# A change to a kernel

A Trainium2 kernel in raw Bass for eight cores. Each change is traced through the code before it is run; then its result is given, and at the end why.

## The inputs

From the reference program:

~~~python
D_MODEL = 2048
BATCH = 8
SEQ = 2048
DEPTH = 1
DEC_BATCH = 16
DEC_SEQ = 2048
PAST_LEN = 128
D_MIX = 2048
ATTN_HEADS = 8
ATTN_KV_HEADS = 2
ATTN_HEAD_DIM = 128
ATTN_WIDTH = ATTN_HEADS * ATTN_HEAD_DIM
KV_WIDTH = ATTN_KV_HEADS * ATTN_HEAD_DIM
MLSTM_HEADS = 4
MLSTM_QK_DIM = 128
MLSTM_V_DIM = 256
MLSTM_QK_WIDTH = MLSTM_HEADS * MLSTM_QK_DIM
MLSTM_WIDTH = MLSTM_HEADS * MLSTM_V_DIM
N_GATE_COLS = 4 * MLSTM_HEADS
GRID_W = 64
ROPE_THETA = 10000.0
Q_BLOCK = 128
CHUNK = 128
EPS = 1e-6
IN_SPLITS = (ATTN_WIDTH, KV_WIDTH, KV_WIDTH, ATTN_WIDTH,
             MLSTM_QK_WIDTH, MLSTM_QK_WIDTH, MLSTM_WIDTH, MLSTM_WIDTH, MLSTM_WIDTH,
             N_GATE_COLS)
D_IN_PROJ = ATTN_WIDTH + 2 * KV_WIDTH + ATTN_WIDTH + 2 * MLSTM_QK_WIDTH + 3 * MLSTM_WIDTH + N_GATE_COLS
kernel_name = "hymba_attn_mlstm_bidir_encoder"
def setup_inputs(seed: int = 0) -> dict:
    key = jax.random.key(seed)
    ks = jax.random.split(key, 9)
    x_prompt = jax.random.normal(ks[0], (BATCH, SEQ, D_MODEL), jnp.float32)
    x_sample = jax.random.normal(ks[1], (DEC_BATCH, DEC_SEQ, D_MODEL), jnp.float32)
    norm_g = 1.0 + 0.02 * jax.random.normal(ks[2], (DEPTH, D_MODEL), jnp.float32)
    w_in = jax.random.normal(ks[3], (DEPTH, D_MODEL, D_IN_PROJ), jnp.float32) * (D_MODEL ** -0.5)
    fb = jnp.linspace(3.0, 6.0, MLSTM_HEADS, dtype=jnp.float32)
    zb = jnp.zeros((MLSTM_HEADS,), jnp.float32)
    gate_base = jnp.concatenate([zb, fb, zb, fb])
    b_gates = gate_base[None, :] + 0.1 * jax.random.normal(ks[4], (DEPTH, N_GATE_COLS), jnp.float32)
    q_norm_g = 1.0 + 0.02 * jax.random.normal(ks[5], (DEPTH, ATTN_HEAD_DIM), jnp.float32)
    k_norm_g = 1.0 + 0.02 * jax.random.normal(ks[6], (DEPTH, ATTN_HEAD_DIM), jnp.float32)
    mlstm_norm_g = 1.0 + 0.02 * jax.random.normal(ks[7], (DEPTH, MLSTM_WIDTH), jnp.float32)
    w_out = jax.random.normal(ks[8], (DEPTH, D_MIX, D_MODEL), jnp.float32) * (D_MIX ** -0.5)
    return {"x_prompt": x_prompt, "x_sample": x_sample, "norm_g": norm_g, "w_in": w_in,
            "b_gates": b_gates, "q_norm_g": q_norm_g, "k_norm_g": k_norm_g,
            "mlstm_norm_g": mlstm_norm_g, "w_out": w_out}
~~~

## The kernel

This version passes the check below. Parts that the changes do not touch are left out, as marked.

~~~python
import numpy as np
from contextlib import ExitStack
import ml_dtypes
import concourse.bass as bass
import concourse.mybir as mybir
from concourse.bass_utils import run_bass_kernel_spmd
F32 = mybir.dt.float32
BF16 = mybir.dt.bfloat16
ALU = mybir.AluOpType
AF = mybir.ActivationFunctionType
AX = mybir.AxisListType
D = 2048
SEQ = 2048
NT = SEQ // 128
KC = D // 128
# ... lines 16 to 33 left out
    for nm, (src, cols) in W_TILES.items():
# ... lines 35 to 68 left out
def build_program(nseq=SEQ_PER_CORE):
    nc = bass.Bass("TRN2", target_bir_lowering=False)
    def din(name, shape, dt=F32):
        return nc.dram_tensor(name, shape, dt, kind="ExternalInput").ap()
# ... lines 73 to 84 left out
    y = nc.dram_tensor("y", [nseq, SEQ, D], F32, kind="ExternalOutput").ap()
    wd = {nm: nc.dram_tensor("wd_" + nm, [128, KC, n], BF16, kind="Internal").ap() for nm, n in wcols.items() if nm != 'G'}
    xnd = nc.dram_tensor("xnd", [SEQ, D], BF16, kind="Internal").ap()
    with ExitStack() as es:
        pe, act, dve, pool, sp = nc.tensor, nc.scalar, nc.vector, nc.gpsimd, nc.sync
        def sb(name, shape, dt):
# ... lines 91 to 97 stand in the diff
        cb = sb("cb", [128, 384], BF16)
        ccol = sb("ccol", [128, 1], F32)
        gcol = sb("gcol", [128, KC], F32)
        gqk = sb("gqk", [128, 3, 128], F32)
        biasb = sb("biasb", [128, 16], F32)
        Wg = sb("Wg", [128, KC, 32], BF16)
# ... lines 104 to 113 left out
        def bank(i):
            return PP[i // 2][:, 512 * (i % 2):512 * (i % 2) + 512]
        def bankb(i):
            return PP[i // 2].bitcast(BF16)[:, 1024 * (i % 2):1024 * (i % 2) + 1024]
        def csl(c):
            return slice(c * 128, (c + 1) * 128)
        mixflat = mixT[:, :, :].rearrange("p k t -> p (k t)")
        arflat = arena[:, :]
        def carve(region, off, shape, dt):
            n = int(np.prod(shape[1:]))
            nb = n * (4 if dt == F32 else 2)
            base, size = (arflat, ARENA) if region == 'ar' else (mixflat, 65536)
            assert off % 4 == 0 and off + nb <= size, (region, off, nb)
            v = base[:, off // 2:(off + nb) // 2]
            if dt == F32:
                v = v.bitcast(F32)
            if len(shape) == 3:
                v = v.rearrange("p (a b) -> p a b", a=shape[1])
            return v
        xin = [carve('ar', 8192 * i, [128, D], F32) for i in range(3)] + [carve('mx', 8192 * i, [128, D], F32) for i in range(2)]
# ... lines 134 to 140 stand in the diff
        NPT = 6
        PT = [carve('ar', o, [128, 1024], BF16) for o in (0, 2048, 4096, 6144, 24576, 26624)]
        zb = [carve('ar', 12352 + 1024 * i, [128, 256], F32) for i in range(8)]
        zp = [carve('mx', o + 1024 * i, [128, 256], F32) for o in (20480, 53248) for i in range(4)]
        zpair = [carve('mx', o, [128, 512], F32) for o in (20480, 22528, 53248, 55296)]
        obf = [carve('ar', o, [128, 4, 128], BF16) for o in (28672, 29696, 22528, 23552)]
# ... lines 147 to 163 left out
        Csb = carve('ar', 8224, [128, NT - 1, 257], BF16)
        kxf = carve('ar', 16128, [128, NT - 1, 128], BF16)
        kxb = [carve('ar', 19968 + 256 * i, [128, 128], BF16) for i in range(4)]
        Pm = [[carve('ar', 20992 + 512 * i + 256 * d, [128, 128], BF16) for d in range(2)] for i in range(2)]
        Csf = [carve('ar', 22016 + 768 * i, [128, 257], BF16) for i in range(2)]
        ob = [carve('ar', 23552 + 512 * i, [128, 256], BF16) for i in range(2)]
# ... lines 170 to 176 stand in the diff
        w_ = {nm: sem("w_" + nm) for nm in wcols if nm != 'G'}
# ... lines 178 to 184 stand in the diff
        ld_res = [sem("ld_res%d" % i) for i in range(4)]
        st_y = [sem("st_y%d" % i) for i in range(4)]
        p_xt, p_q, p_qx, p_z, p_sc, p_pv, p_pa, p_g = (sem("p_" + n) for n in ("xt", "q", "qx", "z", "sc", "pv", "pa", "g"))
        p_qk, p_c0, p_v, p_kx, p_st, p_fr, p_nu, p_oz, p_ot, p_o = (sem("p_" + n) for n in ("qk", "c0", "v", "kx", "st", "fr", "nu", "oz", "ot", "o"))
        a_ss, a_xs, a_qs, a_th, a_ex, a_g, a_mq, a_v, a_h, a_oz, a_os, a_mx = (
            sem("a_" + n) for n in ("ss", "xs", "qs", "th", "ex", "g", "mq", "v", "h", "oz", "os", "mx"))
        d_rl, d_xs, d_hT, d_xg, d_t1, d_rq, d_ta, d_qx, d_z, d_r4, d_n4, d_r5, d_n5 = (
            sem("d_" + n) for n in ("rl", "xs", "hT", "xg", "t1", "rq", "ta", "qx", "z", "r4", "n4", "r5", "n5"))
        d_g, d_mk, d_kx, d_ub, d_pm, d_uf, d_mx, d_dn, d_hr, d_h, d_so, d_sz, d_rm, d_ob, d_y, d_hX, d_w = (
            sem("d_" + n) for n in ("g", "mk", "kx", "ub", "pm", "uf", "mx", "dn", "hr", "h", "so", "sz", "rm", "ob", "y", "hX", "w"))
        g_rs, g_t2, g_rq, g_qr, g_two, g_one, g_csb, g_csf, g_rm, g_w = (
            sem("g_" + n) for n in ("rs", "t2", "rq", "qr", "two", "one", "csb", "csf", "rm", "w"))
        def vq(s, p, T):
            return 64 * s + 16 * p + T + 1
        def vz(s, p, T):
            return 64 * s + 16 * p + T + 1
        def vt(s, t):
            return 256 * s + t + 1
# ... lines 203 to 210 left out
        def vh(s, h, c):
            return 64 * s + 16 * h + c + 1
# ... lines 213 to 216 left out
        def vst(s, h, c):
            return 60 * s + 15 * h + 16 - c
# ... lines 219 to 238 left out
        def wslot(nm, s):
            i, c0, c1 = slot(nm, s)
            return WR[i][:, :, c0:c1]
# ... lines 242 to 293 left out
        def at(s, t, kind):
            return [(p, T, b) for k, p, T, b in ready.get((s, t), []) if k == kind]
# ... lines 296 to 301 left out
        def block_of(t):
            return t // 8 - 1 if t % 8 == 0 and t >= 8 else None
        G1, G2, G3, GT = 205, 209, 213, 192
# ... lines 305 to 314 stand in the diff
            ring = {6: None, 7: None}
            def x_transpose(T):
                for half in range(2):
                    if half == 0:
                        pe.wait_ge(a_xs, vp(0, T))
                    else:
                        pe.wait_ge(d_xs, vp(0, T))
                    if T > 0:
                        pe.wait_ge(d_hT, 2 * T - 1 + half)
# ... lines 324 to 326 left out
            def q_unit(s, p, T, b):
                nh = nheads(p)
                ncol = 512 if nh == 3 else 256
                W = wslot(qname(p), s)
                if T == 0:
                    pe.wait_ge(weights_in(qname(p), s), vw(qname(p), s))
                if p == 0:
                    if s == 0:
                        pe.wait_ge(d_hT, 2 * T + 2)
                    elif T == 0:
                        pe.wait_ge(d_hX, 16 * s)
                        pe.wait_ge(d_y, 64 * s)
# ... lines 339 to 345 stand in the diff
            def z_unit(s, p, T, b, half=0):
                W = wslot('Z%d' % p, s)
# ... lines 348 to 354 stand in the diff
                    yield
            def q_transpose(s, T):
                tp = bankb(2)[:, 0:384].rearrange("p (h e) -> p h e", h=3)
                pe.wait_ge(g_qr, vq(s, 0, T))
# ... lines 359 to 411 left out
            def values(s, t):
# ... lines 413 to 429 left out
                m.then_inc(p_pv, 1)
            def gate_products(s, t):
                pg = bank(7)
                if 2 <= t - GT < 10:
                    i = t - GT - 2
                    if i == 0:
                        pe.wait_ge(g_w, 1)
                        pe.wait_ge(wp_['G'], 16)
                        was, pw, iw = ring[7]
                        if was == 'A':
                            pe.wait_ge(a_qs, vq(s, pw, iw))
                        else:
# ... lines 442 to 448 stand in the diff
                elif t == G1:
                    pe.wait_ge(d_g, vg(s, 1))
                    pe.wait_ge(c_f, 16 * s + 16)
                    for c in range(4):
                        m = pe.matmul(pg[:, csl(c)], Gsb[:, csl(c)], cfT[:, 0, :], start=True, stop=True)
                    m.then_inc(p_g, 1)
                elif t == G2:
# ... lines 456 to 460 left out
                    pe.matmul(pg[:, csl(3)], gt["gi"].rearrange("p t c -> p (t c)"), cfT[:, 0, :], start=True, stop=True).then_inc(p_g, 1)
                elif t == G3:
                    pe.wait_ge(d_g, vg(s, 13))
                    pe.matmul(pg[:, csl(0)], cfT[:, 1, :], diag, start=True, stop=True).then_inc(p_g, 1)
# ... lines 465 to 501 left out
            def out_transpose(s, h, c):
# ... lines 503 to 506 left out
                else:
                    pe.wait_ge(d_ub, vst(s, h, 1))
# ... lines 509 to 511 left out
            def states(s, h):
                W = wslot('QKV%d' % h, s)
                pe.wait_ge(weights_in('QKV%d' % h, s), vw('QKV%d' % h, s))
                for tb in (3, 2, 1, 0):
                    for which in range(2):
                        b = 1 - which
                        if tb < 3:
                            if which == 0:
# ... lines 520 to 522 left out
                        elif h == 0:
                            pe.wait_ge(a_ex, vt(s, 255))
# ... lines 525 to 531 stand in the diff
                    for c in range(4 * tb + 3, 4 * tb - 1, -1):
                        i = 15 - c
                        if c == 0:
                            pe.wait_ge(a_v, vh(s, h, 13))
                            pe.wait_ge(a_mq, 16 * s + 4 * h + 4)
                            pe.matmul(bank(7)[:, 0:128], kTm[:, csl(0)], qTm[:, csl(0)], start=True, stop=True).then_inc(p_c0, 1)
                        b = (6, 7, 2, 3)[i % 4]
                        if i >= 4:
                            pe.wait_ge(a_v, vh(s, h, i - 4))
                        elif h == 0:
                            pe.wait_ge(d_z, vz(s, 3, 15))
                            pe.wait_ge(d_g, vg(s, 14))
                        else:
# ... lines 545 to 551 stand in the diff
                        elif h > 0:
                            pe.wait_ge(d_uf, vu(s, h - 1, 14))
# ... lines 554 to 556 left out
                        pe.transpose(bankb(4)[:, 0:128], kTm[:, csl(c)], identb).then_inc(p_kx, 1)
                        if c + 2 < NT:
# ... lines 559 to 564 stand in the diff
                pe.matmul(bank(4)[:, 0:128], kTm[:, csl(c)], qTm[:, csl(c)], start=True, stop=True)
                pe.matmul(bank(4)[:, 128:385], kxf[:, c - 1, :], vext[:, c - 1, :], start=True, stop=True).then_inc(p_fr, 1)
            def numer(s, h, c):
                i = c % 2
                pe.wait_ge(d_pm, vh(s, h, c))
                if c >= 2:
                    pe.wait_ge(d_h, vh(s, h, c - 2))
                else:
                    pe.wait_ge(a_v, vh(s, h, 15))
                if c > 0:
                    pe.wait_ge(g_csf, vu(s, h, c - 1))
                else:
                    pe.wait_ge(g_csb, vst(s, h, 1))
# ... lines 578 to 584 left out
            def outputs(s, h):
                W = wslot('OZ%d' % h, s)
                pe.wait_ge(weights_in('OZ%d' % h, s), vw('OZ%d' % h, s))
                for c in range(NT):
                    b = 6 + c % 2
                    if 0 < c < NT - 1:
                        front(s, h, c + 1)
                    if c > 0:
# ... lines 593 to 608 stand in the diff
                        numer(s, h, 0)
            def project(s):
                for k in range(64):
                    nb, T = divmod(k, NT)
                    W = wslot('OUT%d' % nb, s)
                    if T == 0:
                        pe.wait_ge(weights_in('OUT%d' % nb, s), vw('OUT%d' % nb, s))
                    if k == 0:
                        for i in range(4):
                            pe.wait_ge(ld_mx[i], 128 * (s + 1))
# ... lines 619 to 637 left out
        def scalar_program():
            def x_square(s, T, src, junk):
                b = T % 2
                if s == 0:
                    act.wait_ge(ld_x[T % 5], 16 * (T // 5 + 1))
# ... lines 643 to 655 stand in the diff
            def x_scale(s, T, src, dst):
                b = T % 2
                act.wait_ge(g_rs, vp(s, T))
                act.wait_ge(a_ss, vp(s, T))
                act.activation(dst[:, 0:1024], src[:, 0:1024], AF.Copy, scale=st[:, 4 + b:5 + b]).then_inc(a_xs, 1)
            def q_square(s, p, T, b):
# ... lines 662 to 664 left out
                act.wait_ge(d_xg, vq(s, p, T))
                if vq(s, p, T) > 2:
                    act.wait_ge(d_rq, vq(s, p, T) - 2)
# ... lines 668 to 680 left out
            def z_tanh(s, p, T, b):
                act.wait_ge(p_z, vz(s, p, T))
                if T >= 8 and not early(s, p, T - 8):
                    act.wait_ge(d_n5, vb(s, 8 * p + 2 * (T // 4) - 3))
                elif T < 8 and p > 0:
                    act.wait_ge(d_n5, vb(s, 8 * p + 2 * (T // 4) - 3))
                act.activation(zt(s, p, T), bank(b)[:, 0:256], AF.Tanh, scale=0.5).then_inc(a_th, 1)
            def early_tanh(T):
                act.wait_ge(p_z, vz(0, 0, T + 1))
                act.activation(zpair[T // 2], bank(6 + T // 2 % 2), AF.Tanh, scale=0.5).then_inc(a_th, 2)
            def first_pass(s):
# ... lines 692 to 697 left out
                for T in range(NT):
                    if s == 0 and T + 2 < NT:
                        x_scale(0, T + 2, xin[(T + 2) % 5], xn0[(T + 2) % 3])
                    if s == 0 and T + 3 < NT:
                        x_square(0, T + 3, xin[(T + 3) % 5], xn0[T % 3])
                    if s == 0 and T in (8, 12):
# ... lines 704 to 709 stand in the diff
                    if 0 <= t < 256:
                        act.wait_ge(p_sc, vt(s, t))
# ... lines 712 to 722 stand in the diff
                        act.wait_ge(a_g, 5 * s + 1)
                        act.activation(lf, lf, AF.Ln, bias=1.0).then_inc(a_g, 1)
# ... lines 725 to 731 left out
                        act.wait_ge(d_g, vg(s, 32))
                        act.activation(thr[:, :, :].rearrange("p t c -> p (t c)"), tA, AF.Exp, scale=-1.0).then_inc(a_g, 1)
# ... lines 734 to 762 stand in the diff
                        i = (c - 1) % 2
                        act.wait_ge(d_so, vh(s, h, c - 1))
# ... lines 765 to 779 left out
                    if c < NT:
                        i = c % 2
                        act.wait_ge(p_oz, vh(s, h, c))
# ... lines 783 to 793 left out
        def vector_program():
            def x_var(s, T):
                b = T % 2
                dve.wait_ge(a_ss, vp(s, T))
                if vp(s, T) > 2:
                    dve.wait_ge(g_rs, vp(s, T) - 2)
                dve.tensor_scalar(st[:, 2 + b:3 + b], st[:, b:b + 1], 1.0 / D, EPS, ALU.mult, ALU.add).then_inc(d_rl, 1)
            def x_scale(s, T, src, dst):
                b = T % 2
                dve.wait_ge(g_rs, vp(s, T))
                dve.wait_ge(a_ss, vp(s, T))
                dve.tensor_scalar(dst[:, 1024:2048], src[:, 1024:2048], st[:, 4 + b:5 + b], None, ALU.mult).then_inc(d_xs, 1)
            def x_evict(T):
# ... lines 807 to 813 stand in the diff
                dve.wait_ge(p_q, vq(s, p, T))
                if vq(s, p, T) > 2:
                    dve.wait_ge(g_t2, vq(s, p, T) - 2)
                    dve.wait_ge(d_t1, vq(s, p, T) - 2)
                dve.tensor_tensor(xg[r][:, 0:nh, :], bank(b)[:, 0:nh * 128].rearrange("p (h e) -> p h e", h=nh), gqk[:, 0:nh, :],
                                  ALU.mult).then_inc(d_xg, 1)
            def q_cos(s, p, T):
                nh, r = nheads(p), T % 2
                dve.wait_ge(d_xg, vq(s, p, T))
                dve.wait_ge(ld_rope[r], vrope(s, p, T))
                if vq(s, p, T) > 2:
                    dve.wait_ge(g_qr, vq(s, p, T) - 2)
                dve.tensor_tensor(t1[r][:, 0:nh, :], xg[r][:, 0:nh, :], tab[r][:, 0:1, :].to_broadcast([128, nh, 128]),
                                  ALU.mult).then_inc(d_t1, 1)
            def q_sum(s, p, T):
                nh, r = nheads(p), T % 2
                dve.wait_ge(a_qs, vq(s, p, T))
                if vq(s, p, T) > 2:
                    dve.wait_ge(g_rq, vq(s, p, T) - 2)
                dve.tensor_scalar(st[:, 24 + 4 * r:24 + 4 * r + nh], st[:, 8 + 4 * r:8 + 4 * r + nh], 1.0 / 128, EPS,
                                  ALU.mult, ALU.add).then_inc(d_rq, 1)
# ... lines 835 to 895 left out
            def gate_steps(s, t):
                gi, lf, bb, gbc, imx, Mx, tA = (gt[n] for n in gnames)
                pg = bank(7)
# ... lines 899 to 959 left out
            def attention(s):
                for t in range(-1, 258):
# ... lines 962 to 982 left out
                    for p, T, b in at(s, t, 'Z'):
# ... lines 984 to 986 left out
                        block_end(s, block_of(t - 1))
            def state_b(s, h, c):
# ... lines 989 to 994 stand in the diff
                else:
                    dve.wait_ge(g_csb, vst(s, h, c + 1))
                    dve.wait_ge(d_ub, vst(s, h, c + 1))
                    dve.scalar_tensor_tensor(Ub, Ub, lam[:, c, 4 + h:5 + h], pd, ALU.mult, ALU.add).then_inc(d_ub, 1)
            def masks(s, h, c, src):
                for d in range(2):
                    v = dve.scalar_tensor_tensor(Pm[c % 2][d], src, eX[:, c, 4 * d + h:4 * d + h + 1], maskb[d], ALU.mult, ALU.mult)
                v.then_inc(d_pm, 1)
            def pre_var(s, h, tb, place):
                T = pre(s, h, tb, place)
                if T is not None:
                    x_var(s + 1, T)
# ... lines 1007 to 1017 stand in the diff
                        i = 15 - c
                        if c == 0:
                            dve.wait_ge(p_c0, 4 * s + h + 1)
                            masks(s, h, 0, bank(7)[:, 0:128])
                        tp = bankb(4)[:, 0:128]
                        dve.wait_ge(p_kx, vh(s, h, i))
                        if c < NT - 4:
                            dve.wait_ge(p_st, vst(s, h, c + 4))
                        if c > 0:
                            v = dve.tensor_scalar(kxb[c % 4], tp, eXl[:, c, 4 + h:5 + h], None, ALU.mult)
                        if c < NT - 1:
                            v = dve.tensor_scalar(kxf[:, c, :], tp, eXl[:, c, h:h + 1], None, ALU.mult)
# ... lines 1030 to 1035 stand in the diff
                            pre_scale(s, h, tb, 1)
                state_b(s, h, 1)
            def state_f(s, h, c):
                pd = bank(4)[:, 128:385]
# ... lines 1040 to 1043 left out
                else:
                    dve.wait_ge(d_uf, vu(s, h, c - 1))
                    dve.scalar_tensor_tensor(Uf, Uf, lam[:, c, h:h + 1], pd, ALU.mult, ALU.add).then_inc(d_uf, 1)
            def outputs(s, h):
                for c in range(NT + 1):
# ... lines 1049 to 1075 left out
                    if c > 0:
                        i = (c - 1) % 2
                        dve.wait_ge(a_os, vh(s, h, c - 1))
                        dve.tensor_scalar(st[:, 66 + i:67 + i], st[:, 64 + i:65 + i], 1.0 / 64, 16.0 * EPS, ALU.mult, ALU.add).then_inc(d_rm, 1)
                    if c < NT:
# ... lines 1081 to 1083 left out
                        dve.scalar_tensor_tensor(hA[i], PP[i][:, 512:768], st[:, 61 + 12 * i:62 + 12 * i], hA[i], ALU.mult, ALU.add).then_inc(d_h, 1)
                    if c > 0:
# ... lines 1086 to 1088 left out
                        dve.scalar_tensor_tensor(ob[i], soz[i][:, 0:256], st[:, 68 + i:69 + i], soz[i][:, 256:512],
                                                 ALU.mult, ALU.mult).then_inc(d_ob, 1)
            def project(s):
                for k in range(64):
                    b = k % 4
                    dve.wait_ge(p_o, 64 * s + k + 1)
                    dve.wait_ge(ld_res[b], 16 * (16 * s + k // 4 + 1))
                    if 16 * s + k // 4 > 0:
                        dve.wait_ge(st_y[b], 16 * (16 * s + k // 4))
# ... lines 1098 to 1105 stand in the diff
                attention(s)
                for h in range(4):
                    states(s, h)
                    outputs(s, h)
                project(s)
        def gpsimd_program():
            def x_root(s, T):
                b = T % 2
                pool.wait_ge(d_rl, vp(s, T))
                if vp(s, T) > 2:
                    pool.wait_ge(a_xs, vp(s, T) - 2)
                    pool.wait_ge(d_xs, vp(s, T) - 2)
                pool.tensor_tensor(st[:, 4 + b:5 + b], st[:, 2 + b:3 + b], nhalf, ALU.pow).then_inc(g_rs, 1)
            def q_sin(s, p, T):
                nh, r = nheads(p), T % 2
                xrot = xg[r][:, 0:nh, :].rearrange("p h (r f e) -> p (h r) f e", r=2, f=2)[:, :, ::-1, :]
                pool.wait_ge(d_xg, vq(s, p, T))
                pool.wait_ge(ld_rope[r], vrope(s, p, T))
                if vq(s, p, T) > 2:
                    pool.wait_ge(d_ta, vq(s, p, T) - 2)
# ... lines 1126 to 1138 left out
            def load(nm):
                pool.dma_start(out=wslot(nm, 0), in_=wsrc[nm]).then_inc(wp_[nm], 16)
            def saved(nm):
                if nseq > 1:
                    pool.wait_ge(w_[nm], 16)
            def first_pass(s):
# ... lines 1145 to 1150 left out
                for T in range(NT):
                    if s == 0 and T + 3 < NT:
                        x_root(0, T + 3)
                    if s == 0 and T == 3:
                        pool.wait_ge(g_w, 1)
                        pool.dma_start(out=Wg[:, :, 0:16], in_=wsrc['G']).then_inc(wp_['G'], 16)
                    q_sin(s, 0, T)
                    q_root(s, 0, T)
            def loads(t):
                if t == 12:
                    pool.wait_ge(p_q, vq(0, 0, 15))
                    saved('AB0')
                    load('AB2')
# ... lines 1164 to 1174 stand in the diff
                if t == 64 + 53:
                    pool.wait_ge(p_q, vq(0, 2, 15))
# ... lines 1177 to 1183 stand in the diff
                    load('QKV0')
            def attention(s):
                for t in range(-1, 260):
# ... lines 1187 to 1192 left out
                    if t == 2:
                        pool.wait_ge(p_sc, vt(s, 0))
# ... lines 1195 to 1203 left out
            def keep_state_b(s, h, c):
                pool.wait_ge(d_ub, vst(s, h, c))
                pool.tensor_copy(Csb[:, c - 1, :], Ub).then_inc(g_csb, 1)
            def states(s, h):
                if h == 0:
                    pool.wait_ge(p_pv, vt(s, 255))
                    pool.memset(vext[:, :, 256:257], 1.0).then_inc(g_one, 1)
                if s == 0:
                    if h == 0:
                        pool.wait_ge(p_z, vz(0, 3, 15))
                        saved('A3')
                        saved('Z3')
                    else:
                        pool.wait_ge(p_oz, vh(0, h - 1, 15))
                        saved('OZ%d' % (h - 1))
# ... lines 1219 to 1228 stand in the diff
            def outputs(s, h):
                pool.wait_ge(ld_mx[2], 128 * (s + 1))
                if s == 0 and h < 3:
                    pool.wait_ge(p_v, vh(0, h, 15))
                    saved('QKV%d' % h)
                    load('QKV%d' % (h + 1))
                for c in range(NT + 1):
                    if c + 1 < NT:
# ... lines 1237 to 1245 left out
            pool.memset(Wg[:, :, :], 0.0).then_inc(g_w, 1)
# ... lines 1247 to 1257 left out
        def sync_program():
# ... lines 1259 to 1280 left out
            def load(nm, s):
                sp.dma_start(out=wslot(nm, s), in_=wd[nm]).then_inc(w_[nm], 16)
            def save(nm):
                if nseq > 1:
                    sp.wait_ge(wp_[nm], 16)
                    sp.dma_start(out=wd[nm], in_=wslot(nm, 0)).then_inc(w_[nm], 16)
            def first_pass(s):
                if s == 0:
                    sp.dma_start(out=ccol[:], in_=c_col[:]).then_inc(c_a, 16)
                    sp.dma_start(out=cb[:], in_=c_bf[:]).then_inc(c_a, 16)
                    sp.dma_start(out=gcol[:], in_=norm_g[:]).then_inc(c_a, 16)
# ... lines 1292 to 1300 left out
                    sp.wait_ge(wp_['AB0'], 16)
                    for T in range(3, 7):
                        x_load(T)
                else:
                    sp.wait_ge(p_o, 64 * s)
                    load('Z0', s)
                    load('A1', s)
                for T in range(NT):
# ... lines 1309 to 1335 stand in the diff
                sp.dma_start(out=mixT[:, 2 * p + hh, 512 * qb:512 * qb + 512].rearrange("p (q e) -> p q e", q=4),
                             in_=obf[b % 4].rearrange("p q e -> p (q e)"), transpose=True).then_inc(ld_mx[b % 4], 16)
            def attention(s):
                for t in range(-1, 260):
# ... lines 1340 to 1345 left out
                    for p, T, b in at(s, t - 2, 'A'):
                        if t - 2 >= 0:
                            rope_after(s, p, T)
                    for p, T, b in at(s, t - 3, 'A'):
                        if t - 3 >= 0:
# ... lines 1351 to 1378 stand in the diff
                        sp.wait_ge(p_z, vz(s, 3, 15))
                    else:
                        sp.wait_ge(p_oz, vh(s, h - 1, 15))
                    load('OZ%d' % h, s)
                elif h > 0:
# ... lines 1384 to 1389 left out
            def outputs(s, h):
                if h == 3:
                    sp.wait_ge(p_v, vh(s, 3, 15))
                    sp.wait_ge(wp_['OUT0'], 16)
                    if s == 0 and nseq > 1:
                        sp.wait_ge(w_['QKV3'], 16)
                    load('OUT0', s)
                elif s > 0:
                    sp.wait_ge(p_v, vh(s, h, 15))
# ... lines 1399 to 1404 stand in the diff
            def project(s):
                sp.wait_ge(p_oz, vh(s, 3, 15))
                sp.wait_ge(wp_['OUT1'], 16)
                if s == 0 and nseq > 1:
                    sp.wait_ge(w_['OZ3'], 16)
# ... lines 1410 to 1415 left out
                for k in range(64):
                    nb, T = divmod(k, NT)
                    if T == 0 and nb in (1, 2):
                        sp.wait_ge(p_o, 64 * s + k)
                        sp.wait_ge(wp_['OUT%d' % (nb + 1)], 16)
                        load('OUT%d' % (nb + 1), s)
# ... lines 1422 to 1432 stand in the diff
                        sp.dma_start(out=tab[1], in_=c_rope[1]).then_inc(ld_rope[1], 16)
                    sp.wait_ge(d_y, 64 * s + k + 1)
                    sp.dma_start(out=y[s, csl(T), 512 * nb:512 * nb + 512], in_=ysb[k % 4]).then_inc(st_y[k % 4], 16)
# ... lines 1436 to 1444 left out
            for b in range(4):
                sp.wait_ge(st_y[b], 256 * nseq)
# ... lines 1447 to 1482 left out
~~~

## The check

Each version is built for the chip and then run in the instruction-level simulator with its race detector on. The run must end, and the outputs must be finite and agree with the reference within bounds. A version can fail by a data race, a semaphore race, a deadlock, NaN or inf, wrong values, a read of memory that it has not written, or a refusal by the build. The simulator fills memory that was never written with NaN and refuses most reads of bytes that still belong to an earlier tile. The race detector takes semaphore waits and drains, with what follows from them, as order. Queue order serves between TensorE's matmuls and transposes, except in the row-tile case below; on another engine it does not order a compute instruction's write after an earlier compute instruction's read, whatever the distance. It also counts as data races, when nothing orders them, two engines on one PSUM bank and 32-partition quadrant, reads included; two matmuls from different row tiles of one tiling mode into one bank and quadrant; and two Pool instructions in which different Q7 cores both read or both write the same 16 partitions, the cores being counted from each operand's start partition. A wait on an engine's compute instruction covers its earlier compute instructions. Most reads of SBUF or PSUM bytes last written under another tensor's name are refused, padding included.

## Change 1, to the kernel above

~~~diff
--- before.py
+++ after.py
@@ -91,7 +91,7 @@
             return es.enter_context(nc.sbuf_tensor(name, shape, dt))
         def sem(name):
             return es.enter_context(nc.semaphore(name))
-        hT = sb("hT", [128, KC, SEQ], BF16)
+        hT = sb("hT", [128, NT, KC, 128], BF16)
         mixT = sb("mixT", [128, KC, SEQ], BF16)
         WR = [sb("WR%d" % i, [128, KC, 512], BF16) for i in range(2)]
         arena = sb("arena", [128, ARENA // 2], BF16)
@@ -134,7 +134,7 @@
         xn0 = [carve('ar', 24576 + 4096 * i, [128, D], BF16) for i in range(2)] + [carve('mx', 16384, [128, D], BF16)]
         PA = PP[2].bitcast(BF16).rearrange("p (k e) -> p k e", k=KC)
         xf = [carve('mx', 49152 + 8192 * i, [128, D], F32) for i in range(2)]
-        xnm = carve('ar', 26624, [128, D], BF16)
+        xnm = [carve('ar', 23552 + 4096 * i, [128, D], BF16) for i in range(2)]
         qT = [carve('mx', 32768 + 8192 * i, [128, 2, SEQ], BF16) for i in range(2)]
         kT = [carve('mx', 49152 + 4096 * i, [128, SEQ], BF16) for i in range(2)]
         vx = [carve(*o, [128, NT, 129], BF16) for o in (('mx', 57344), ('ar', 8192))]
@@ -170,7 +170,7 @@
         soz = [carve('ar', 24576 + 2048 * i, [128, 512], F32) for i in range(2)]
         hA = [carve('ar', 28672 + 1024 * i, [128, 256], F32) for i in range(2)]
         Uf = carve('ar', 39936, [128, 257], F32)
-        Ub = carve('ar', 24576, [128, 257], F32)
+        Ub = carve('ar', 22016, [128, 257], F32)
         xres = [carve('ar', 30720 + 2048 * i, [128, 512], F32) for i in range(4)]
         ysb = [carve('ar', 2048 * i, [128, 512], F32) for i in range(4)]
         wp_ = {nm: sem("wp_" + nm) for nm in wcols}
@@ -178,7 +178,7 @@
         c_a, c_b, c_f = sem("c_a"), sem("c_b"), sem("c_f")
         ld_x = [sem("ld_x%d" % i) for i in range(5)]
         ld_xf = [sem("ld_xf%d" % i) for i in range(2)]
-        st_xn, ld_hT = sem("st_xn"), [sem("ld_hT%d" % i) for i in range(4)]
+        st_xn, ld_hT = [sem("st_xn%d" % i) for i in range(2)], [sem("ld_hT%d" % i) for i in range(4)]
         ld_rope = [sem("ld_rope%d" % i) for i in range(2)]
         ld_qx = [sem("ld_qx%d" % i) for i in range(4)]
         ld_mx = [sem("ld_mx%d" % i) for i in range(4)]
@@ -305,10 +305,9 @@
         def pre(s, h, tb, place):
             if s + 1 >= nseq or h == 3:
                 return None
-            order = [(3, 1)] if h == 0 else []
-            for k in (2, 1, 0) if h == 0 else (3, 2, 1, 0):
-                order += [(k, 0), (k, 1)] if k == 2 or (h == 0 and k == 1) else [(k, 0)]
-            return (0, 6, 11)[h] + order.index((tb, place)) if (tb, place) in order else None
+            order = ([(3, 0), (2, 0), (2, 1), (1, 0), (0, 0)], [(3, 0), (2, 0), (2, 1), (1, 0), (1, 1), (0, 0)],
+                     [(3, 0), (3, 1), (2, 0), (1, 0), (0, 0)])[h]
+            return (0, 5, 11)[h] + order.index((tb, place)) if (tb, place) in order else None
         def vp(s, T):
             return 16 * s + T + 1
         def tensor_program():
@@ -339,7 +338,7 @@
                     if T >= 3:
                         pe.wait_ge(a_qs, vq(s, 0, T - 3))
                 for kc in range(KC):
-                    m = pe.matmul(bank(b)[:, 0:ncol], hT[:, kc, csl(T)], W[:, kc, 0:ncol], start=(kc == 0), stop=(kc == KC - 1))
+                    m = pe.matmul(bank(b)[:, 0:ncol], hT[:, T, kc, :], W[:, kc, 0:ncol], start=(kc == 0), stop=(kc == KC - 1))
                     if kc == KC - 1:
                         m.then_inc(p_q, 1)
                     yield
@@ -348,7 +347,7 @@
                 if T == 0:
                     pe.wait_ge(weights_in('Z%d' % p, s), vw('Z%d' % p, s))
                 for kc in range(KC):
-                    m = pe.matmul(bank(b)[:, 256 * half:256 * half + 256], hT[:, kc, csl(T)], W[:, kc, :],
+                    m = pe.matmul(bank(b)[:, 256 * half:256 * half + 256], hT[:, T, kc, :], W[:, kc, :],
                                   start=(kc == 0), stop=(kc == KC - 1))
                     if kc == KC - 1:
                         m.then_inc(p_z, 1)
@@ -442,7 +441,7 @@
                             pe.wait_ge(d_z, vz(s, pw, iw))
                     for kc in range(2 * i, 2 * i + 2):
                         for j in range(4):
-                            m = pe.matmul(pg[32 * j:32 * j + 32, :], Wg[:, kc, :], hT[:, kc, 512 * j:512 * j + 512],
+                            m = pe.matmul(pg[32 * j:32 * j + 32, :], Wg[:, kc, :], hT[:, 4 * j:4 * j + 4, kc, :],
                                           start=(kc == 0), stop=(kc == KC - 1), tile_position=(0, 32 * j))
                     if i == 7:
                         m.then_inc(p_g, 1)
@@ -525,7 +524,7 @@
                         else:
                             pe.wait_ge(d_h, vh(s, h - 1, 14))
                         for kc in range(KC):
-                            m = pe.matmul(bank(b), W[:, kc, csl(which)], hT[:, kc, 512 * tb:512 * tb + 512], start=(kc == 0), stop=(kc == KC - 1))
+                            m = pe.matmul(bank(b), W[:, kc, csl(which)], hT[:, 4 * tb:4 * tb + 4, kc, :], start=(kc == 0), stop=(kc == KC - 1))
                         m.then_inc(p_qk, 1)
                         if tb == 3 and h > 0:
                             out_transpose(s, h - 1, 14 + which)
@@ -545,7 +544,7 @@
                             pe.wait_ge(d_h, vh(s, h - 1, 15))
                             pe.wait_ge(d_sz, vh(s, h - 1, 14 + i if i < 2 else 15))
                         for kc in range(KC):
-                            m = pe.matmul(bank(b)[:, 0:256], hT[:, kc, csl(c)], W[:, kc, 256:512], start=(kc == 0), stop=(kc == KC - 1))
+                            m = pe.matmul(bank(b)[:, 0:256], hT[:, c, kc, :], W[:, kc, 256:512], start=(kc == 0), stop=(kc == KC - 1))
                         m.then_inc(p_v, 1)
                         if i > 0:
                             pe.wait_ge(d_kx, vh(s, h, i - 1))
@@ -559,6 +558,7 @@
                             state_b(s, h, c + 2)
             def front(s, h, c):
                 if c == 1:
+                    pe.wait_ge(a_v, vh(s, h, 15))
                     pe.wait_ge(d_kx, vh(s, h, 15))
                 else:
                     pe.wait_ge(d_uf, vu(s, h, c - 2))
@@ -593,16 +593,18 @@
                         numer(s, h, c)
                     if c >= 2:
                         pe.wait_ge(d_sz, vh(s, h, c - 2))
+                    elif c == 1:
+                        pe.wait_ge(a_v, vh(s, h, 13))
+                        pe.wait_ge(d_pm, vh(s, h, 0))
                     else:
-                        pe.wait_ge(a_v, vh(s, h, 15))
-                        pe.wait_ge(d_pm, vh(s, h, 0))
+                        pe.wait_ge(a_v, vh(s, h, 12))
                     for kc in range(KC):
-                        m = pe.matmul(bank(b), hT[:, kc, csl(c)], W[:, kc, :], start=(kc == 0), stop=(kc == KC - 1))
+                        m = pe.matmul(bank(b), hT[:, c, kc, :], W[:, kc, :], start=(kc == 0), stop=(kc == KC - 1))
                         if c == 0 and kc == 3:
                             state_b(s, h, 1)
                         if c == 0 and kc == 7:
                             front(s, h, 1)
-                        if c >= 2 and kc == 3:
+                        if c >= 2 and kc == (11 if c == 2 else 3):
                             out_transpose(s, h, c - 2)
                     m.then_inc(p_oz, 1)
                     if c == 0:
@@ -643,13 +645,15 @@
                     if T >= 3:
                         act.wait_ge(p_xt, 2 * (T - 2))
                 else:
-                    act.wait_ge(ld_xf[b], 16 * (8 * (s - 1) + T // 2 + 1))
-                    if T > 0:
-                        act.wait_ge(st_xn, 16 * (16 * (s - 1) + T))
-                    else:
+                    act.wait_ge(ld_xf[1 - b], 16 * (8 * (s - 1) + T // 2 + 1))
+                    if T > 1:
+                        act.wait_ge(st_xn[1 - b], 16 * (8 * (s - 1) + T // 2))
+                    elif T == 0:
                         act.wait_ge(ld_mx[0], 128 * s)
                         act.wait_ge(ld_mx[1], 128 * s)
-                        act.wait_ge(p_pv, vt(s - 1, 255))
+                        act.wait_ge(p_pv, vt(s - 1, 251))
+                    else:
+                        act.wait_ge(ld_mx[3], 128 * s)
                 if vp(s, T) > 2:
                     act.wait_ge(d_rl, vp(s, T) - 2)
                 act.activation(junk, src, AF.Square, accum_out=st[:, b:b + 1]).then_inc(a_ss, 1)
@@ -704,6 +708,32 @@
                         for i in range(2):
                             early_tanh(T - 8 + 2 * i)
                     q_square(s, 0, T, (0, 1, 3)[T % 3])
+            def load(nm, s):
+                act.dma_start(out=wslot(nm, s), in_=wd[nm]).then_inc(w_[nm], 16)
+            def save(nm):
+                if nseq > 1:
+                    act.wait_ge(wp_[nm], 16)
+                    act.dma_start(out=wd[nm], in_=wslot(nm, 0)).then_inc(w_[nm], 16)
+            def weights(s, t):
+                if s > 0:
+                    if t == 12:
+                        act.wait_ge(p_q, vq(s, 0, 15))
+                        load('AB2', s)
+                    elif t == 47:
+                        act.wait_ge(p_q, vq(s, 1, 15))
+                        load('Z1', s)
+                    elif t == 56:
+                        act.wait_ge(p_z, vz(s, 0, 15))
+                        load('Z2', s)
+                    elif t == 64 + 53:
+                        act.wait_ge(p_q, vq(s, 2, 15))
+                        load('A3', s)
+                        load('Z3', s)
+                    elif t == 128 + 57:
+                        act.wait_ge(p_z, vz(s, 2, 15))
+                        load('QKV0', s)
+                elif t in (3, 16, 24, 42, 72, 84, 135, 150, 215):
+                    save(('AB0', 'A1', 'Z0', 'AB2', 'Z1', 'Z2', 'A3', 'Z3', 'QKV0')[(3, 16, 24, 42, 72, 84, 135, 150, 215).index(t)])
             def attention(s):
                 lf, tA = gt["lf"].rearrange("p t c -> p (t c)"), gt["tA"].rearrange("p t c -> p (t c)")
                 for t in range(-1, 257):
@@ -712,11 +742,12 @@
                         if t >= NPT:
                             act.wait_ge(p_pv, vt(s, t - NPT))
                         act.activation(PT[t % NPT], spair[t % 2][:, 0:1024], AF.Exp, scale=128.0 ** -0.5).then_inc(a_ex, 1)
-                    for p, T, b in at(s, t, 'Z'):
-                        z_tanh(s, p, T, b)
                     for p, T, b in at(s, t - 1 if t >= 0 else -1, 'A'):
                         if t != 0:
                             q_square(s, p, T, b)
+                    for p, T, b in at(s, t, 'Z'):
+                        z_tanh(s, p, T, b)
+                    weights(s, t)
                     if t == GT + 15:
                         act.wait_ge(d_g, vg(s, 7))
                         act.activation(lf, lf, AF.Exp, scale=-1.0).then_inc(a_g, 1)
@@ -734,29 +765,30 @@
             def pre_square(s, h, tb, place):
                 T = pre(s, h, tb, place)
                 if T is not None:
-                    x_square(s + 1, T, xf[T % 2], xnm)
+                    x_square(s + 1, T, xf[1 - T % 2], xnm[1 - T % 2])
             def pre_scale(s, h, tb, place):
                 T = pre(s, h, tb, place)
                 if T is not None:
-                    x_scale(s + 1, T, xf[T % 2], xnm)
+                    x_scale(s + 1, T, xf[1 - T % 2], xnm[1 - T % 2])
             def states(s, h):
                 for tb in (3, 2, 1, 0):
                     pre_square(s, h, tb, 0)
                     act.wait_ge(p_qk, 32 * s + 8 * h + 2 * (3 - tb) + 1)
                     act.activation(qTm[:, 512 * tb:512 * tb + 512], bank(1), AF.Copy, scale=128.0 ** -0.5).then_inc(a_mq, 1)
-                    pre_scale(s, h, tb, 0)
                     for c in range(4 * tb + 3, 4 * tb - 1, -1):
                         i = 15 - c
                         b = (6, 7, 2, 3)[i % 4]
                         act.wait_ge(p_v, vh(s, h, i))
                         act.copy(vext[:, c, 0:256], bank(b)[:, 0:256]).then_inc(a_v, 1)
                         if i % 4 == 1:
+                            pre_scale(s, h, tb, 0)
                             pre_square(s, h, tb, 1)
                         if i % 4 == 3:
                             pre_scale(s, h, tb, 1)
             def outputs(s, h):
                 if s + 1 < nseq and h < 3:
-                    act.wait_ge(st_xn, 16 * (16 * s + (6, 11, 16)[h]))
+                    for i in range(2):
+                        act.wait_ge(st_xn[i], 16 * (8 * s + ((2, 3), (5, 6), (8, 8))[h][i]))
                 act.wait_ge(ld_mx[3], 128 * (s + 1))
                 for c in range(NT + 2):
                     if 1 <= c <= NT:
@@ -807,7 +839,7 @@
                 for half in range(2):
                     ks = slice(8 * half, 8 * half + 8)
                     dve.wait_ge(p_xt, 2 * T + half + 1)
-                    dve.tensor_tensor(hT[:, ks, csl(T)], PA[:, ks, :], gcol[:, ks].unsqueeze(2).to_broadcast([128, 8, 128]),
+                    dve.tensor_tensor(hT[:, T, ks, :], PA[:, ks, :], gcol[:, ks].unsqueeze(2).to_broadcast([128, 8, 128]),
                                       ALU.mult).then_inc(d_hT, 1)
             def q_gain(s, p, T, b):
                 nh, r = nheads(p), T % 2
@@ -989,6 +1021,8 @@
                 pd = bank(5)[:, 0:257]
                 dve.wait_ge(p_st, vst(s, h, c))
                 if c == NT - 1:
+                    if h == 0:
+                        dve.wait_ge(ld_mx[2], 128 * (s + 1))
                     if s + h > 0:
                         dve.wait_ge(g_csb, vst(s, h, c) - 1)
                     dve.tensor_copy(Ub, pd).then_inc(d_ub, 1)
@@ -1007,11 +1041,9 @@
             def pre_scale(s, h, tb, place):
                 T = pre(s, h, tb, place)
                 if T is not None:
-                    x_scale(s + 1, T, xf[T % 2], xnm)
+                    x_scale(s + 1, T, xf[1 - T % 2], xnm[1 - T % 2])
             def states(s, h):
                 for tb in (3, 2, 1, 0):
-                    pre_var(s, h, tb, 0)
-                    pre_scale(s, h, tb, 0)
                     dve.wait_ge(p_qk, 32 * s + 8 * h + 2 * (3 - tb) + 2)
                     dve.tensor_copy(kTm[:, 512 * tb:512 * tb + 512], bank(0)).then_inc(d_mk, 1)
                     for c in range(4 * tb + 3, 4 * tb - 1, -1):
@@ -1030,6 +1062,10 @@
                         v.then_inc(d_kx, 1)
                         if c + 2 < NT:
                             state_b(s, h, c + 2)
+                        if i % 4 == 0:
+                            pre_var(s, h, tb, 0)
+                        if i % 4 == 1:
+                            pre_scale(s, h, tb, 0)
                         if i % 4 == 2:
                             pre_var(s, h, tb, 1)
                         if i % 4 == 3:
@@ -1098,8 +1134,10 @@
                     dve.tensor_tensor(ysb[b], bank(b), xres[b], ALU.add).then_inc(d_y, 1)
                     if s + 1 < nseq and k >= 8 and (k - 8) % 3 == 0 and k < 8 + 3 * KC:
                         kc = (k - 8) // 3
-                        dve.wait_ge(ld_hT[kc % 4], 16 * (4 * s + kc // 4 + 1))
-                        dve.tensor_scalar(hT[:, kc, :], hT[:, kc, :], gcol[:, kc:kc + 1], None, ALU.mult).then_inc(d_hX, 1)
+                        if kc == 0:
+                            for i in range(4):
+                                dve.wait_ge(ld_hT[i], 64 * (s + 1))
+                        dve.tensor_scalar(hT[:, :, kc, :], hT[:, :, kc, :], gcol[:, kc:kc + 1], None, ALU.mult).then_inc(d_hX, 1)
             dve.memset(st[:, 81:82], 0.0).then_inc(d_w, 1)
             for s in range(nseq):
                 first_pass(s)
@@ -1164,11 +1202,11 @@
                 if t in (24, 36, 78, 92):
                     nm = 'OUT%d' % (24, 36, 78, 92).index(t)
                     pool.dma_start(out=wd[nm], in_=wsrc[nm]).then_inc(wp_[nm], 16)
-                if t == 48:
+                if t == 47:
                     pool.wait_ge(p_q, vq(0, 1, 15))
                     saved('A1')
                     load('Z1')
-                if t == 57:
+                if t == 56:
                     pool.wait_ge(p_z, vz(0, 0, 15))
                     saved('Z0')
                     load('Z2')
@@ -1177,7 +1215,7 @@
                     saved('AB2')
                     load('A3')
                     load('Z3')
-                if t == 128 + 58:
+                if t == 128 + 57:
                     pool.wait_ge(p_z, vz(0, 2, 15))
                     saved('Z1')
                     saved('Z2')
@@ -1219,10 +1257,10 @@
                     load('OZ%d' % h)
                 for i in range(NT):
                     tb = 3 - i // 4
+                    if 15 - i + 2 < NT:
+                        keep_state_b(s, h, 17 - i)
                     if i % 4 == 0 and pre(s, h, tb, 0) is not None:
                         x_root(s + 1, pre(s, h, tb, 0))
-                    if 15 - i + 2 < NT:
-                        keep_state_b(s, h, 17 - i)
                     if i % 4 == 2 and pre(s, h, tb, 1) is not None:
                         x_root(s + 1, pre(s, h, tb, 1))
                 keep_state_b(s, h, 1)
@@ -1309,27 +1347,16 @@
                     if s == 0 and T + 7 < NT:
                         x_load(T + 7)
                     rope_after(s, 0, T)
-            def weights(s, t):
-                if s > 0:
-                    if t == 12:
-                        sp.wait_ge(p_q, vq(s, 0, 15))
-                        load('AB2', s)
-                    elif t == 48:
-                        sp.wait_ge(p_q, vq(s, 1, 15))
-                        load('Z1', s)
-                    elif t == 57:
-                        sp.wait_ge(p_z, vz(s, 0, 15))
-                        load('Z2', s)
-                    elif t == 64 + 53:
-                        sp.wait_ge(p_q, vq(s, 2, 15))
-                        load('A3', s)
-                        load('Z3', s)
-                    elif t == 128 + 58:
-                        sp.wait_ge(p_z, vz(s, 2, 15))
-                        load('QKV0', s)
-                else:
-                    for nm in {2: ('AB0',), 18: ('A1',), 26: ('Z0',), 38: ('AB2',), 72: ('Z1',), 84: ('Z2',), 135: ('A3',), 150: ('Z3',), 215: ('QKV0',)}.get(t, ()):
-                        save(nm)
+            def pre_load(s, T):
+                if T == 0:
+                    sp.wait_ge(p_pv, vt(s, 127))
+                elif T == 1:
+                    sp.wait_ge(p_pv, vt(s, 255))
+                elif T < NT:
+                    sp.wait_ge(a_xs, vp(s + 1, T - 2))
+                    sp.wait_ge(d_xs, vp(s + 1, T - 2))
+                if T < NT:
+                    sp.dma_start(out=xf[1 - T % 2], in_=x[s + 1, csl(T), :]).then_inc(ld_xf[1 - T % 2], 16)
             def mix_turn(s, b):
                 p, hh, qb, _ = where(8 * b)
                 sp.wait_ge(d_n5, vb(s, b))
@@ -1351,28 +1378,20 @@
                             q_turn(s, p, T)
                     if block_of(t - 3) is not None:
                         mix_turn(s, block_of(t - 3))
-                    weights(s, t)
                     if t == 192:
                         sp.wait_ge(p_sc, vt(s, 191))
                         sp.dma_start(out=cfT, in_=c_f32[:]).then_inc(c_f, 16)
-            def pre_load(s, T):
-                if T < 2:
-                    sp.wait_ge(p_pv, vt(s, 255))
-                elif T < NT:
-                    sp.wait_ge(a_xs, vp(s + 1, T - 2))
-                    sp.wait_ge(d_xs, vp(s + 1, T - 2))
-                if T < NT:
-                    sp.dma_start(out=xf[T % 2], in_=x[s + 1, csl(T), :]).then_inc(ld_xf[T % 2], 16)
+                    if t == 200 and s + 1 < nseq:
+                        pre_load(s, 0)
             def pre_store(s, h, tb, place):
                 T = pre(s, h, tb, place)
                 if T is not None:
                     sp.wait_ge(a_xs, vp(s + 1, T))
                     sp.wait_ge(d_xs, vp(s + 1, T))
-                    sp.dma_start(out=xnd[csl(T), :], in_=xnm).then_inc(st_xn, 16)
+                    sp.dma_start(out=xnd[csl(T), :], in_=xnm[1 - T % 2]).then_inc(st_xn[1 - T % 2], 16)
                     pre_load(s, T + 2)
             def states(s, h):
                 if h == 0 and s + 1 < nseq:
-                    pre_load(s, 0)
                     pre_load(s, 1)
                 if s > 0:
                     if h == 0:
@@ -1399,6 +1418,12 @@
                     load('QKV%d' % (h + 1), s)
                 if s == 0 and h > 0:
                     save('OZ%d' % h)
+                if h == 3 and s + 1 < nseq:
+                    for i in range(2):
+                        sp.wait_ge(st_xn[i], 128 * (s + 1))
+                    for T in range(NT):
+                        sp.wait_ge(p_oz, vh(s, 3, T))
+                        sp.dma_start(out=hT[:, T, :, :], in_=xnd[csl(T), :], transpose=True).then_inc(ld_hT[T % 4], 16)
             def res_load(s, k):
                 nb, T = divmod(k, NT)
                 sp.dma_start(out=xres[k % 4], in_=x[s, csl(T), 512 * nb:512 * nb + 512]).then_inc(ld_res[k % 4], 16)
@@ -1422,11 +1447,6 @@
                     if k == 48 and s + 1 < nseq:
                         sp.wait_ge(p_o, 64 * s + 48)
                         load('AB0', s + 1)
-                    if s + 1 < nseq and k % 3 == 0 and k < 3 * KC:
-                        kc = k // 3
-                        if kc == 0:
-                            sp.wait_ge(st_xn, 16 * 16 * (s + 1))
-                        sp.dma_start(out=hT[:, kc, :], in_=xnd[:, csl(kc)], transpose=True).then_inc(ld_hT[kc % 4], 16)
                     if s + 1 < nseq and k == 4:
                         sp.wait_ge(g_csf, vu(s, 3, 14))
                         sp.dma_start(out=tab[0], in_=c_rope[0]).then_inc(ld_rope[0], 16)
~~~

### Trace

1. The hunks, in order.
 - `hT` becomes `[128, NT, KC, 128]`, the same 65536 bytes per partition.
 - `xnm` becomes two 4096-byte buffers in the arena, 23552..27648 and 27648..31744.
 - `Ub` moves to arena 22016..23044.
 - `st_xn` becomes two semaphores.
 - `pre` gets three order lists.
 - Matmul reads of `hT` are re-indexed.
 - `front` gains an `a_v` wait, `outputs` gets finer waits for banks 6 and 7, and one `out_transpose` moves to kc 11.
 - ACT `x_square` gets new waits. `weights` and the saves move from SP to ACT, two of the loads one step earlier.
 - `xf` and `xnm` are indexed by `1 - T % 2`.
 - The DVE and Pool pre-steps move behind the state work.
 - `pre_load(s, 0)` goes to t = 200.
 - The hT transposes become 16 per sequence, in `outputs` of head 3. Project loses its own.

2. `hT` layout. Besides the in-place scaling by `gcol` in `project`, the writers are `hT[:, T, ks, :]` in `x_evict` and the transposing DMA into `hT[:, T, :, :]`. Token T*128+e, channel kc*128+p is at `[p, T, kc, e]` in both. The readers `hT[:, T, kc, :]` and `hT[:, 4 * tb:4 * tb + 4, kc, :]` (four runs of 128, 512 columns) agree. For the DMA, in is [128 tokens, 2048] and out is [128, 16, 128], the form `mix_turn` uses with q = 4. The dtype is bf16, the destination SBUF and the issuer SP, as the Trainium skill's DMA page requires of a transpose. Dim 0 carries the partitions.

3. Is the hT refill ordered? SP waits `st_xn[i] >= 128 * (s + 1)`. Each parity stores 8 chunks of 16, so 128 per sequence. Then `p_oz >= vh(s, 3, T)` covers the last PE read of chunk T, because the QKV, gate and Z reads are earlier on PE. DVE waits `ld_hT[i] >= 64 * (s + 1)`: four DMAs of 16 on each. The scaling follows that full count, and PE waits `d_hX` 16*s. All transposes stay on SP; ACT issues only plain copies, so no second transposing stream arises. Closed.

4. `pre` counts. Head 0 has T 0..4, head 1 has 5..10, head 2 has 11..15. Odd T goes to index 0 and even T to 1. After head 0: odd 2, even 3; after head 1: 5 and 6; then 8 and 8. ACT's `((2, 3), (5, 6), (8, 8))` matches. In `x_square`, T = 5 waits `st_xn[0]` at 16*(8(s-1)+2), which is the stores of T = 1 and 3. Closed.

5. What lies under `xnm`, head 0? T = 0 uses 27648..31744. `PT[5]` (26624..28672) was last used at t = 251, hence `vt(s - 1, 251)`. `obf[0]` and `obf[1]` are covered by `ld_mx[0]` and `ld_mx[1]` at 128 each (8 blocks). T = 1 uses 23552..27648: `obf[3]` is covered by `ld_mx[3]`, and `PT[4]` (t = 250) by the earlier wait. Bytes 30720..31744 are newly covered; the tensors of lines 147 to 163 are left out, so nothing printed closes or opens that kilobyte.

6. Heads 1 and 2. T = 5 and T = 11 come first, at `tb` 3, and write `xnm[0]` over both `ob`. PE reads `ob` 14 and 15 in `out_transpose(s, h - 1, 14 + which)`, inside the same states. Can ACT's square overtake that? ACT's `outputs` runs `range(NT + 2)`, so its last trip (c = 17) serves c - 2 = 15. The body of that part (765 to 779) is left out, but the trip count fits an eviction of transpose 15, after which ACT reaches `states`. `soz` and `hA` reads precede `ob` 15 on the DVE chain. In the other direction, the `st_xn` waits stand at the head of ACT's `outputs`.

7. `Ub` at 22016..23044. `obf[2]` (22528..23552) is met by the new `dve.wait_ge(ld_mx[2], 128 * (s + 1))`. `Csf` (22016..22530, 22784..23298) also overlaps. At the next head, DVE's first `Ub` write waits `p_st`, which PE issues after `numer(s, h, 15)`, which waited `g_csf`; so it follows the old Csf writes and reads.

8. Within a head: is Pool's first Csf write ordered after Pool's own read of `Ub` in `keep_state_b(s, h, 1)`? Pool queue order does not serve. Csf for chunk 1 follows `d_uf` of chunk 0, which follows `p_fr` of `front(s, h, 1)`. That front is issued before `numer(s, h, 0)`, where PE waits `g_csb` at `vst(s, h, 1)`. The printed lines therefore give no chain. DVE lines 1040 to 1043 and 1049 to 1075 and Pool lines 1237 to 1245 decide it, and are left out: a DVE step that takes numer 0 (`p_nu`) before `state_f(s, h, 0)`, or a Pool wait, would give the order. This remains open.

9. PSUM in `outputs`. State values use banks (6, 7, 2, 3)[i % 4]. c = 0 uses bank 6, last used at i = 12: `a_v` 12. c = 1 uses bank 7: i = 13, plus chunk 0's product read by `masks`: `d_pm` 0. `numer(s, h, 0)` still waits `a_v` 15. `front(s, h, 1)` reads `vext` chunk 0 (i = 15) and gained that wait. `state_b(s, h, 1)` at kc 3 reads chunk 1 and no longer sits behind `a_v` 15. Its body is left out, yet at i = 2 it reads chunk 15 when no printed PE wait of that head covers `a_v` 0, so the passing kernel needs such a wait inside it. Closed as far as printed.

10. Deadlock in the pre-steps. At i = 4 DVE does `state_b(13)`, then `x_var`. Pool at i = 4 does `keep_state_b(13)`, then `x_root`. At i = 5 DVE and ACT scale. DVE's `state_b(12)` needs `g_csb` 13, which Pool issues before the root. PE at i needs `a_v` only up to i-2, so ACT's stop at i = 5 starves nothing earlier. At i = 0 Pool has no keep. Place 1: ACT squares at 1, DVE var at 2, Pool root at 2, scale at 3. No cycle.

11. ACT weights. Pool's `saved('AB0')` at t = 12 follows ACT's save at 3; A1 saved at 16, needed at 47; Z0 at 24, needed at 56; AB2 at 42; Z1 and Z2 at 72 and 84, needed at 185; QKV0 at 215. Each save waits `wp_` of an earlier Pool load. For s > 0, ACT at t = 47 waits `p_q` of unit (1, 15) after exp 47 is issued, so PE's scores and values up to there can proceed. The `ready` table is left out. Each `w_` count is taken in steps with a full wait between.

12. `pre_load(s, 0)` at t = 200 fills `xf[1]`, mix 57344..65536. `vx[0]` there (57344..61472) serves t < 128, and SP waits `p_pv` at `vt(s, 127)`. `xf[0]` lies on `kT`, so T = 1 keeps the wait for 255. Owners of 61472..65536 are not printed. The gates' `cfT` is loaded after score 191, which points at `qT[0]`, not here.

13. Forecast. Counts, parities, banks and queue moves hold. The riskiest access is Pool's Csf write over `Ub`, which only left-out lines can order; the kilobyte at 30720 is next. The precise waits on 251, `ld_mx[2]` and `ld_mx[3]` fit the overlaps printed. No printed line shows a definite fault, so a pass is somewhat likelier, with a data race as the main alternative.

Verdict before the run: it passes the check (chance of passing: 60 in 100).

### Result

The version failed with a data race.

~~~text
RaceCondition: Single-core race (core 0)
WRITE(arena) without proper synchronization with prior op READ(arena) which is Pool instruction #251, but this WRITE is only synchronized with Pool instructions through #250.
Prior Instruction I-52151 :  PL TensorCopy out=[dt.bfloat16@arena_set+4112:[[20608, 128], [1, 257]]] in=[dt.float32@arena_set+5504:[[10304, 128], [1, 257]]]  update:S[g_csb]++1
Current Instruction I-52157 :  PL TensorCopy out=[dt.bfloat16@arena_set+11392:[[20608, 128], [1, 257]]] in=[dt.float32@arena_set+9984:[[10304, 128], [1, 257]]]  update:S[g_csf]++1
~~~

## Trying a fix

Step 8 found this and left it open. Pool #251 is `keep_state_b(s, h, 1)` reading `Ub` (5504*4 = 22016); the write at 11392*2 = 22784 is `Csf[1]`. The moved `Ub` line set it off. Pool must wait for `g_csb` at `vst(s, h, 1)` before `Csf`.

~~~diff
--- before.py
+++ after.py
@@ -1266,4 +1266,5 @@
                 keep_state_b(s, h, 1)
             def outputs(s, h):
+                pool.wait_ge(g_csb, vst(s, h, 1))
                 pool.wait_ge(ld_mx[2], 128 * (s + 1))
                 if s == 0 and h < 3:
~~~

Each head adds 15 to `g_csb`, and `vst(s, h, 1)` is exactly the total after its last keep, so the wait covers every Pool read of `Ub` before either `Csf` buffer is written. That keep is already issued and needs only `d_ub`, so no cycle arises. The next head's `Ub` write is ordered through `numer(s, h, 15)` and `p_st`. The remaining risk is a second race hidden behind this one, chiefly under `xnm` at 30720..31744. Chance of passing: 77 in 100.

The patched version passed the check.

The run confirms that this wait closes the race and that the check finds no second one, at 30720..31744 included; the patched version was not run on a chip. The patch removes the race that the check reports with a true order between the two Pool copies. That the `Csf` writes stand below the added wait rests on left-out lines of Pool's `outputs` (1237 to 1245); the passing run agrees with it. It keeps every hunk of the change and gives up only Pool's freedom to go on in `outputs` before its last `Ub` copy of the head has completed.

## Why change 1 failed

The check's rule decides: outside TensorE, queue order does not order a compute instruction's write after an earlier compute instruction's read. Before the change `Ub` lay at 24576 to 25604, apart from both `Csf` buffers, so the pair needed no order.

On a chip, both copies cover the 128 partitions from start 0, so each Q7 core overwrites only what it read itself. The Trainium skill's GPSIMD page has a core start the next instruction after finishing its share, so only the checker objects; not run.

The trace in hindsight. Step 8 asked the right question and traced the right chain, ending with "The printed lines therefore give no chain", then left it open because unseen lines might order the pair; step 13 turned that into a likely pass. It was not weighed that those lines are unchanged and belong to a kernel in which `Ub` (24576) and `Csf` (22016 to 23298) shared no byte, so nothing there needed such an order. The hunks add `dve.wait_ge(ld_mx[2], 128 * (s + 1))` for the `obf[2]` overlap, but no wait in Pool's `outputs` for `Csf`. With Pool queue order not serving, the printed text made a data race the better forecast.

Step 8 also wrote of `Csf` for chunk 1 without saying which buffer; it is `Csf[1]`, which shares 260 bytes with `Ub`. The second worry, the kilobyte at 30720, stands unchanged in the patched version, so the check finds no fault in it. Step 5 said that nothing printed bears on that kilobyte, but the printed `xres[0]` (30720 to 32768) covers it. Step 1 also miscounted: three loads, not two, come one step earlier, `Z1` (48 to 47), `Z2` (57 to 56) and `QKV0` (128 + 58 to 128 + 57). Neither slip touches the fault.

To carry over. When a change moves a buffer onto bytes that another buffer uses, look for an order made by waits or a drain, direct or through other engines, between the last read of the one and the first write of the other, also when both are on one engine other than TensorE. Unchanged lines written while the two were disjoint had no reason to hold it.
